# A change to a kernel

A Trainium2 kernel in Tile for eight cores. Each change is traced through the code before it is run; then its result is given, and at the end why.

## The inputs

From the reference program:

~~~python
D_MODEL = 1024
BATCH = 1
SEQ = 512
DEPTH = 2
HEAD_DIM = 64
MIX_WIDTH = D_MODEL
N_HEADS_TOTAL = MIX_WIDTH // HEAD_DIM
N_HEADS_DIFF = N_HEADS_TOTAL // 4
N_HEADS_DIL = (N_HEADS_TOTAL - N_HEADS_DIFF) // 2
N_HEADS_NA = N_HEADS_TOTAL - N_HEADS_DIFF - N_HEADS_DIL
DIFF_QK_DIM = HEAD_DIM // 2
DIL_PATTERNS = ((128, 1), (512, 4), (2048, 16))
GRID_W = 64
NA_KH = 8
NA_KW = 16
D_FF = 2816
CONV_W = 3
ROPE_THETA = 10000.0
Q_BLOCK = 128
EPS = 1e-6
NEG = -1e30
kernel_name = "hybrid_diff_dilated_neighborhood_encoder"
_drawn_inputs = setup_float32
def setup_float32(seed: int = 0) -> dict:
    key = jax.random.key(0)
    ks = jax.random.split(key, 16)
    D = D_MODEL
    def nrm(k, shape, s):
        return jax.random.normal(k, shape, jnp.float32) * s
    return {
        "x": nrm(ks[0], (BATCH, SEQ, D), 1.0),
        "c": nrm(ks[1], (BATCH, D), 1.0),
        "w_ada": nrm(ks[2], (DEPTH, D, 6 * D), 0.5 * D ** -0.5),
        "b_ada": nrm(ks[3], (DEPTH, 6 * D), 0.02),
        "g_attn": 1.0 + nrm(ks[4], (DEPTH, D), 0.02),
        "w_in": nrm(ks[5], (DEPTH, D, 3 * MIX_WIDTH), D ** -0.5),
        "diff_lambda": nrm(ks[6], (DEPTH, 4, DIFF_QK_DIM), 0.1),
        "diff_subln": 1.0 + nrm(ks[7], (DEPTH, HEAD_DIM), 0.02),
        "na_rpb": nrm(ks[8], (DEPTH, N_HEADS_NA, 2 * NA_KH - 1, 2 * NA_KW - 1), 0.1),
        "w_out": nrm(ks[9], (DEPTH, MIX_WIDTH, D), MIX_WIDTH ** -0.5),
        "g_ffn": 1.0 + nrm(ks[10], (DEPTH, D), 0.02),
        "w_up": nrm(ks[11], (DEPTH, D, 2 * D_FF), D ** -0.5),
        "conv_w": nrm(ks[12], (DEPTH, CONV_W, D_FF), CONV_W ** -0.5),
        "conv_b": nrm(ks[13], (DEPTH, D_FF), 0.02),
        "w_down": nrm(ks[14], (DEPTH, D_FF, D), D_FF ** -0.5),
        "g_final": 1.0 + nrm(ks[15], (D,), 0.02),
    }
def setup_float32(seed=0):
    import zlib
    import numpy as np
    out = dict(_drawn_inputs(seed))
    spreads = {}
    factors = {'g_attn': 8.0,
     'diff_lambda': 8.0,
     'diff_subln': 8.0,
     'na_rpb': 8.0,
     'g_ffn': 6.884,
     'conv_b': 8.0,
     'g_final': 2.849}
    for name, (base, spread) in spreads.items():
        noise = np.random.default_rng([zlib.crc32(name.encode()), seed]).standard_normal(out[name].shape)
        drawn = base * np.exp(spread * noise) if base else spread * noise
        out[name] = __import__('jax').numpy.asarray(drawn.astype(out[name].dtype))
    for name, factor in factors.items():
        out[name] = (out[name] * factor).astype(out[name].dtype)
    return out
def setup_inputs():
    return {k: jnp.asarray(v).astype(jnp.bfloat16) for k, v in setup_float32(0).items()}
~~~

## The kernel

This version passes the check below. Parts that the changes do not touch are left out, as marked.

~~~python
import math
import numpy as np
import concourse.bass as bass
from concourse import mybir
BF = mybir.dt.bfloat16
F16 = mybir.dt.float16
F32 = mybir.dt.float32
ALU = mybir.AluOpType
ACT = mybir.ActivationFunctionType
AX = mybir.AxisListType
NEG = -1e30
GROUPS = [list(range(8))]
EPS = 1e-6
FL = 1088
P_A = ((0, 240), (240, 512))
P_B = ((0, 256), (256, 512))
P_D = ((0, 240), (240, 512))
F_CUTS = (((0, 120), (120, 240)), ((240, 331), (331, 422), (422, 512)))
# ... lines 19 to 32 left out
def _tables():
# ... lines 34 to 68 left out
    st = np.clip(col - 8, 0, 48)
# ... lines 70 to 77 left out
def kernel(tc, ins, outs):
    nc = tc.nc
    pe, dve, act, pool, sp = nc.tensor, nc.vector, nc.scalar, nc.gpsimd, nc.sync
    tab_np, base_np, cm_np = _tables()
    it = nc.inline_tensor
    d_tab = it(tab_np.astype(np.float32), name="t_tab")
    d_base = it(_bf(base_np), name="t_base")
    d_cm = it(_bf(cm_np), name="t_cm")
    d_id = it(np.eye(128, dtype=np.float32), name="t_id")
    d_anti = it(_bf(np.eye(128)[::-1]), name="t_anti")
    pid = sp.partition_id()
    hiA = pid >> 2
    hiB = (pid + 2) >> 3
    import contextlib
    with contextlib.ExitStack() as st:
        wp = st.enter_context(tc.sbuf_pool(name="wts", bufs=1))
        wk = st.enter_context(tc.sbuf_pool(name="wrk", bufs=2))
        ps = st.enter_context(tc.psum_pool(name="ps", bufs=6))
        pt = st.enter_context(tc.psum_pool(name="pt", bufs=2))
        scr = [nc.dram_tensor(f"toep{l}", (2, 8, FL), BF, kind="Internal") for l in range(2)]
        def T(shape, dt, name, tag=None):
            return wp.tile(shape, dt, name=name, tag=tag or name)
        def W(shape, dt, tag, bufs=None):
# ... lines 101 to 159 stand in the diff
        pool.dma_start(out=subl[:], in_=ins["diff_subln"].rearrange("(o l) f -> o l f", o=1).to_broadcast([128, 2, 64]))
        pool.dma_start(out=vec[14:16], in_=ins["g_ffn"][:, :])
        pool.dma_start(out=vec[16:17], in_=ins["g_final"].rearrange("(a f) -> a f", a=1))
# ... lines 163 to 168 stand in the diff
        def load_rest(l):
            wout[l] = T([128, 8, 128], BF, f"wout{l}", "wout")
            wup[l] = T([128, 8, 2, 352], BF, f"wup{l}", "wup")
            wdn[l] = T([128, 3, 1024], BF, f"wdn{l}", "wdn")
            w = ins["w_out"][l]
            sp.dma_start(out=wout[l][0:64, 0:4], in_=w[0:256].rearrange("(r p) f -> p r f", p=64))
            sp.dma_start(out=wout[l][0:64, 4:8], in_=w[768:1024].rearrange("(r p) f -> p r f", p=64))
            sp.dma_start(out=wout[l][64:128, 0:8], in_=w[256:768].rearrange("(r p) f -> p r f", p=64))
            src = ins["w_up"][l].rearrange("(r p) (s e f) -> p r s e f", p=128, s=2, e=8)
            for s in range(2):
                sp.dma_start(out=wup[l][:, :, s], in_=src[:, :, s, bass.ds(pid, 1), :].rearrange("p r e f -> p r (e f)"))
            w = ins["w_down"][l]
            sp.dma_start(out=wdn[l][:, 0:2], in_=w[0:256].rearrange("(k p) f -> p k f", p=128))
            sp.dma_start(out=wdn[l][0:96, 2], in_=w[256:352])
# ... lines 183 to 188 stand in the diff
        dve.memset(ones_h[:], 1.0)
        ones_f = T([128, 128], F32, "ones_f")
        dve.memset(ones_f[:], 1.0)
        mhalf = T([128, 8], F32, "mhalf")
        dve.memset(mhalf[:], -0.5)
        cf, th = T([128, 8], F32, "cf"), T([128, 8], F32, "th")
        act.activation(th[:], c_sb[:], ACT.Tanh, scale=0.5)
        dve.tensor_scalar(cf[:], c_sb[:], 0.5, None, ALU.mult)
        cs = T([128, 2, 8], F16, "cs")
        csf = T([128, 8], F32, "csf")
        dve.scalar_tensor_tensor(csf[:], th[:], 1.0, cf[:], ALU.add, ALU.mult)
# ... lines 200 to 215 stand in the diff
            s2 = W([128, 12], F32, "ada2", 2)
            dve.tensor_copy(s2[:, 0:2 * len(chunks)], a[:, 0:2 * len(chunks)])
            for n_, i in enumerate(chunks):
                dve.scalar_tensor_tensor(mod[l][:, i:i + 1], s2[:, 2 * n_:2 * n_ + 1], vc[:, 6 * l + i:6 * l + i + 1], s2[:, 2 * n_ + 1:2 * n_ + 2], ALU.add, ALU.add)
                if i in (1, 4):
                    k = 0 if i == 1 else 1
                    dve.scalar_tensor_tensor(gsc[l][:, k:k + 1], mod[l][:, i:i + 1], 1.0, vc[:, 12 + 2 * k + l:13 + 2 * k + l], ALU.add, ALU.mult)
        def gather(dst, src, pat, stream):
            with tc.collective(replica_groups=GROUPS, shared_outs=[d[:] for d in dst], sems=len(dst), stream=stream) as cc:
                for d, s, p_, sem in zip(dst, src, pat, cc.sems):
# ... lines 226 to 246 stand in the diff
        rstd0 = T([128, 512], F32, "rstd0")
        drms0 = T([128, 4, 128], F16, "drms0")
        rp0 = mm()
        for t in range(4):
            dg_ = W([128, 128], F32, "dg32")
            dve.tensor_scalar(dg_[:], ident[:], rcol0[:, t:t + 1], None, ALU.mult)
            pe.matmul(rp0[:, 128 * t:128 * t + 128], lhsT=ones_f[:], rhs=dg_[:], start=True, stop=True)
            dve.tensor_scalar(drms0[:, t], id16[:], rms0[:, t:t + 1], None, ALU.mult)
        act.activation(rstd0[:], rp0[:], ACT.Copy)
# ... lines 256 to 263 left out
        cwc = T([128, 3, 8], F32, "cwc")
        X = T([128, 512], F32, "X")
        def small_consts():
            p = pt.tile([128, 4, 128], BF, tag="tp", name="tpv2")
# ... lines 268 to 289 left out
            p = pt.tile([128, 4, 128], BF, tag="tp", name="tpo")
# ... lines 291 to 294 left out
        def late_mods_a():
            ada(0, (2, 4, 3, 5))
            for i in (3, 4, 2, 5):
                load_ada(1, i)
        def late_mods_b():
            ada(1, (0, 1, 3, 4, 2, 5))
            shs = T([128, 3], F16, "shs")
            dve.tensor_copy(shs[:, 0:1], mod[0][:, 3:4])
            dve.tensor_copy(shs[:, 1:2], mod[1][:, 0:1])
            dve.tensor_copy(shs[:, 2:3], mod[1][:, 3:4])
            gather([shg], [shs], [AG], "s0")
        def ffn_bias(l):
            b = mm()
            for s in range(2):
                for k, (o, n) in enumerate(CHS):
                    for r in range(8):
                        pe.matmul(b[0:n, 3 * s + k:3 * s + k + 1], lhsT=wup[l][:, r, s, o:o + n], rhs=shg[:, r, 2 * l:2 * l + 1], start=r == 0, stop=r == 7)
            bgu = T([128, 6], F32, f"bgu{l}")
            nbg = T([128, 3], F32, f"nbg{l}")
            cb = T([128, 3], F32, f"cb{l}")
            cd = T([128, 9, 128], F16, f"cd{l}", "cd")
            g = T([128, 3, 514], F16, f"g{l}", "g")
            for k, (o, n) in enumerate(CHS):
                dve.tensor_copy(bgu[0:n, k:k + 1], b[0:n, k:k + 1])
                dve.tensor_copy(bgu[0:n, 3 + k:4 + k], b[0:n, 3 + k:4 + k])
                dve.tensor_scalar(nbg[0:n, k:k + 1], bgu[0:n, k:k + 1], -1.0, None, ALU.mult)
                dve.tensor_copy(g[0:n, k, 0:1], nbg[0:n, k:k + 1])
                dve.tensor_copy(g[0:n, k, 513:514], nbg[0:n, k:k + 1])
                ws = W([128, 1], F32, "wsum", 3)
# ... lines 324 to 330 stand in the diff
            for r in range(8):
                pe.matmul(b[:, 0:384], lhsT=sh(r).to_broadcast([128, 128]), rhs=win[l][:, r], start=r == 0, stop=r == 7)
            o = T([128, 384], F16, f"bqkv{l}", "bqkv")
            act.activation(o[:], b[:, 0:384], ACT.Copy)
            return o
        def rope(l, q, s0, s1, dst):
            n = s1 - s0
            dt = F32 if l == 0 else F16
            t1, t2 = W([128, 512], dt, "t1"), W([128, 512], dt, "t2")
            dve.tensor_tensor(t1[:, 0:n], q[:, s0:s1], cosr[:, s0:s1], ALU.mult)
            dve.tensor_tensor(t2[:, 0:n], q[:, s0:s1], sinr[:, s0:s1], ALU.mult)
            pe.matmul(dst[:, s0:s1], lhsT=(ident if l == 0 else id16)[:], rhs=t1[:, 0:n], start=True, stop=False)
            pe.matmul(dst[:, s0:s1], lhsT=rotT if l == 0 else rot16[:], rhs=t2[:, 0:n], start=False, stop=True)
        def vt(l, vq, rb, s0, s1):
            dve.tensor_tensor(vT[:, s0:s1], vq[:, s0:s1], rb, ALU.mult)
        def v_tiles(v):
            tp = pt.tile([128, 4, 128], F16, tag="tp", name="tpvt")
            for k in range(4):
                pe.transpose(tp[:, k], vT[:, 128 * k:128 * k + 128], id16[:])
            act.activation(v[:], tp[:], ACT.Copy)
        def attn_a(l, t, kst, qs):
            sl = slice(128 * t, 128 * t + 128)
            bo = 384 - 128 * t
            es = []
            nm = W([128, 3], F32, "nm", 4)
            sm = W([128, 3], F32, "sm", 4)
            for u in range(3):
                s = mm()
                slot = 0 if u < 2 else 1
                if u != 1:
                    pe.matmul(s[:], lhsT=anti[:], rhs=toep[l][:, slot, bo:bo + 512], start=True, stop=False)
                pe.matmul(s[:], lhsT=qs[u][:, sl], rhs=kst[slot][:], start=u == 1, stop=True)
                dve.tensor_reduce(nm[:, u:u + 1], s[:], AX.X, ALU.max, negate=True)
                e = W([128, 512], F16, "e", 7)
                act.activation(e[:], s[:], ACT.Exp, bias=nm[:, u:u + 1], accum_out=sm[:, u:u + 1])
                es.append(e)
            return es, sm
        def attn_b(l, t, st_, v, oT, off):
            es, sm = st_
            sl = slice(128 * t - off, 128 * t - off + 128)
            rc = W([128, 3], F32, "rc", 4)
            dve.reciprocal(rc[:], sm[:])
            d0, d1 = W([128, 128], F16, "d0", 3), W([128, 128], F16, "d1", 3)
            dve.tensor_scalar(d0[:], id16[:], rc[:, 0:1], None, ALU.mult)
            dve.tensor_scalar(d1[:], id16[:], rc[:, 1:2], lamn[:, l:l + 1], ALU.mult, ALU.mult)
            tb = pt.tile([128, 4, 128], F16, tag="tp", name="tpb")
# ... lines 377 to 379 left out
            dve.tensor_copy(pB[:], tb[:])
            ta = mm()
            for k in range(4):
                ks = slice(128 * k, 128 * k + 128)
                pe.matmul(ta[:, ks], lhsT=es[0][:, ks], rhs=d0[:], start=True, stop=False)
                pe.matmul(ta[:, ks], lhsT=es[1][:, ks], rhs=d1[:], start=False, stop=True)
            pA = W([128, 4, 128], F16, "pT", 4)
            act.activation(pA[:], ta[:].rearrange("p (a b) -> p a b", a=4), ACT.Copy)
            o = mm()
# ... lines 389 to 394 stand in the diff
            ss = W([128, 1], F32, "oss", 2)
            act.activation(sq[:], o[:, 0:64], ACT.Square, accum_out=ss[:])
            f1 = W([128, 1], F32, "f1", 2)
            dve.tensor_scalar(f1[:], ss[:], 1.0 / 64, EPS, ALU.mult, ALU.add)
            pool.tensor_tensor(f1[:], f1[:], mexp[:], ALU.pow)
            dve.scalar_tensor_tensor(o16[:, 0:64], o[:, 0:64], f1[:], gv[:, l], ALU.mult, ALU.mult)
            tp = pt.tile([128, 4, 128], F16, tag="tp", name="tpo2")
            pe.transpose(tp[:, 0], o16[:], id16[:])
            act.activation(oT[:, sl], tp[:, 0], ACT.Copy)
        def norm_send(l, kind, s0, s1, stream):
            n = s1 - s0
            nt = (n + 127) // 128
            nm = f"{l}{kind}{s0}"
# ... lines 408 to 443 stand in the diff
                dve.tensor_tensor(rm[:, 0:nt], ms[:, 0:nt], rc[:, 0:nt], ALU.mult)
# ... lines 445 to 452 stand in the diff
            dve.tensor_scalar(xg[:, 0:n], X[:, s0:s1], vc[:, 16:17], None, ALU.mult)
            xq = W([128, 272], BF, "xsq1")
            act.activation(xq[:, 0:n], X[:, s0:s1], ACT.Square)
            q, q2 = mm(), mm()
            fs32 = T([128, nt, 66], F32, f"fs{i}")
            fs = fs32[:].bitcast(F16)
            dve.memset(fs32[:], 0.0)
            for k, (a, b) in enumerate(cuts):
                a, b = a - s0, b - s0
                pe.transpose(q[0:b - a, 128 * k:128 * k + 128], xg[:, a:b], ident[:])
                pe.matmul(q2[0:b - a, k:k + 1], lhsT=xq[:, a:b], rhs=ones_b[:, 0:1], start=True, stop=True)
            for k, (a, b) in enumerate(cuts):
                m = b - a
                if k % 2:
                    act.activation(fs[0:m, k, 0:128], q[0:m, 128 * k:128 * k + 128], ACT.Copy)
                else:
                    dve.tensor_copy(fs[0:m, k, 0:128], q[0:m, 128 * k:128 * k + 128])
# ... lines 470 to 475 stand in the diff
            dve.tensor_reduce(ssf[:, 0:nt], fv[:, :, :, 64].rearrange("p r t -> p t r"), AX.X, ALU.add)
            dve.tensor_scalar(ssf[:, 0:nt], ssf[:, 0:nt], EPS, None, ALU.add)
            pool.tensor_tensor(rf[:, 0:nt], ssf[:, 0:nt], mhalf[:, 0:nt], ALU.pow)
            for k, (a, b) in enumerate(cuts):
                m = b - a
                ot = W([128, 8, 128], BF, "ot", 3)
                if k % 2:
                    act.activation(ot[0:m], fh[0:m, :, k, 0:128], ACT.Copy, scale=rf[0:m, k:k + 1])
                else:
                    dve.tensor_scalar(ot[0:m], fh[0:m, :, k, 0:128], rf[0:m, k:k + 1], None, ALU.mult)
                (sp, act)[k % 2].dma_start(out=outs[0][0, a:b, :], in_=ot[0:m].rearrange("p r f -> p (r f)"))
        pend = None
        vT = T([128, 512], F16, "vT")
        for l in range(2):
            v = T([128, 4, 128], F16, f"v{l}", "v")
            qs = [T([128, 512], F16, f"qs{l}{u}", f"qs{u}") for u in range(3)]
            if l == 0:
                sh0 = T([128, 8, 1], F16, "sh0")
# ... lines 494 to 562 stand in the diff
            def send_o(h):
                og[h] = T([128, 8, 256], F16, f"og{l}{h}", f"og{h}")
                gather([og[h]], [oT[h]], [AG], f"b{h}")
            def out_proj(h):
                s0, s1 = P_B[h]
                q = mm()
                for r in range(8):
# ... lines 570 to 612 stand in the diff
                    t_ = W([128, 272], F32, "tz", 3)
                    act.activation(t_[0:m, 0:nd], z[0:m, 0:nd], ACT.Tanh, bias=cb[0:m, k:k + 1])
                    zc = W([128, 272], F32, "zc", 3)
                    act.activation(zc[0:m, 0:nd], z[0:m, 0:nd], ACT.Identity, bias=cb[0:m, k:k + 1])
                    dve.scalar_tensor_tensor(t_[0:m, 0:nd], t_[0:m, 0:nd], 1.0, zc[0:m, 0:nd], ALU.add, ALU.mult)
                    dve.scalar_tensor_tensor(a[0:m, k, d0:d1], u[0:m, k, d0:d1], bgu[0:m, 3 + k:4 + k], t_[0:m, 0:nd], ALU.add, ALU.mult)
            def down(h):
                d0, d1 = P_D[h]
                nd = d1 - d0
                dp = T([128, 8, nd], F16, f"dp{l}{h}", ("wl", "wh")[h])
                for j in range(8):
                    q = mm()
                    for k, (o, m) in enumerate(CHS):
                        pe.matmul(q[:, 0:nd], lhsT=wdn[l][0:m, k, 128 * j:128 * j + 128], rhs=a[0:m, k, d0:d1], start=k == 0, stop=k == 2)
                    if j % 2:
                        act.activation(dp[:, j], q[:, 0:nd], ACT.Copy)
                    else:
                        dve.tensor_copy(dp[:, j], q[:, 0:nd])
                dg = T([128, 8, nd], F16, f"dg{l}{h}", ("dg0", "xT")[h])
                with tc.collective(replica_groups=GROUPS, shared_outs=[dg[:]], sems=1, stream=f"d{h}") as cc:
                    (sem,) = cc.sems
# ... lines 634 to 640 stand in the diff
                for r in range(8):
# ... lines 642 to 658 stand in the diff
~~~

## The check

Each version is built for the chip and then run in the instruction-level simulator with its race detector on. The run must end, and the outputs must be finite and agree with the reference within bounds. A version can fail by a data race, a semaphore race, a deadlock, NaN or inf, wrong values, a read of memory that it has not written, or a refusal by the build. The simulator fills memory that was never written with NaN and refuses most reads of bytes that still belong to an earlier tile. Tile gives a tile its slot at its first write; tiles of one tag take their slots in the order in which the code first writes them, while other ready work may be reordered; a deadlock over slots is found when the kernel is built. The race detector takes semaphore waits and drains, with what follows from them, as order. Queue order serves between TensorE's matmuls and transposes, except in the row-tile case below; on another engine it does not order a compute instruction's write after an earlier compute instruction's read, whatever the distance. It also counts as data races, when nothing orders them, two engines on one PSUM bank and 32-partition quadrant, reads included; two matmuls from different row tiles of one tiling mode into one bank and quadrant; and two Pool instructions in which different Q7 cores both read or both write the same 16 partitions, the cores being counted from each operand's start partition. A wait on an engine's compute instruction covers its earlier compute instructions. Most reads of SBUF or PSUM bytes last written under another tensor's name are refused, padding included.

## Change 1, to the kernel above

~~~diff
--- before.py
+++ after.py
@@ -101,59 +101,29 @@
             return wk.tile(shape, dt, tag=tag, name=tag, bufs=bufs)
         def mm(tag="mm"):
             return ps.tile([128, 512], F32, tag=tag, name=tag)
-        c_sb = T([128, 8], BF, "c_sb")
-        sp.dma_start(out=c_sb[:], in_=ins["c"][0, :].rearrange("(p j) -> p j", j=8))
         wada = [[None] * 6 for l in range(2)]
         def load_ada(l, i, q=sp):
             src = ins["w_ada"][l].rearrange("(p j) (s e f) -> p j s e f", j=8, s=6, e=8)
             wada[l][i] = wp.tile([128, 8, 128], BF, name=f"wada{l}{i}", tag="wada", bufs=8)
             q.dma_start(out=wada[l][i][:], in_=src[:, :, i, bass.ds(pid, 1), :].rearrange("p j e f -> p j (e f)"))
+        c_sb = T([128, 8], BF, "c_sb")
+        sp.dma_start(out=c_sb[:], in_=ins["c"][0, :].rearrange("(p j) -> p j", j=8))
+        x_n = T([128, 4, 1024], BF, "x_n", "big2")
+        def load_x(t, q):
+            q.dma_start(out=x_n[:, t], in_=ins["x"][0, t * 128:(t + 1) * 128, :])
         ident = T([128, 128], F32, "ident")
         act.dma_start(out=ident[:], in_=d_id[:, :])
+        load_x(0, act)
         vec = T([32, 128], BF, "vec")
         dve.memset(vec[:], 0.0)
         act.dma_start(out=vec[12:14], in_=ins["g_attn"][:, :])
         load_ada(0, 1)
+        load_ada(0, 0)
         sp.dma_start(out=vec[0:12], in_=ins["b_ada"].rearrange("l (s e f) -> (l s) e f", s=6, e=8)[:, bass.ds(pid, 1), :].rearrange("a e f -> a (e f)"))
-        load_ada(0, 0)
-        x_n = T([128, 4, 1024], BF, "x_n", "big2")
-        for t in range(4):
-            act.dma_start(out=x_n[:, t], in_=ins["x"][0, t * 128:(t + 1) * 128, :])
-        CHS = ((0, 128), (128, 128), (256, 96))
-        win = [T([128, 8, 384], BF, f"win{l}") for l in range(2)]
-        def load_win(l):
-            src = ins["w_in"][l].rearrange("(r p) f -> p r f", p=128)
-            qa, qb = 64 * pid, 64 * pid + 768 * hiB
-            offs = (qa + 1792 * hiA, 768 + qb, 256 + qa + 1920 * hiA, 1152 + qb, 512 + qa + 2048 * hiA, 1536 + qb)
-            for i in (2, 3, 0, 1, 4, 5):
-                o = nc.s_assert_within(offs[i], 0, 3008, skip_runtime_bounds_check_because="pid is in range(8), so every head offset lies in w_in")
-                sp.dma_start(out=win[l][:, :, 64 * i:64 * i + 64], in_=src[:, :, bass.ds(o, 64)])
-        load_win(0)
-        tabT = T([128, 1156], F32, "tabT")
-        sp.dma_start(out=tabT[:], in_=d_tab[bass.ds(pid, 1)].rearrange("e p f -> p (e f)"))
-        cosT, sinT, rotT, mskT = tabT[:, 0:512], tabT[:, 512:1024], tabT[:, 1024:1152], tabT[:, 1152:1156]
-        anti = T([128, 128], BF, "anti")
-        act.dma_start(out=anti[:], in_=d_anti[:, :])
-        cmT = T([128, 2, 896], BF, "cmT")
-        toep = [T([128, 2, 896], BF, f"toep{l}") for l in range(2)]
-        def scr_toep(l):
-            s = scr[l]
-            pool.dma_start(out=s[:, :, :], in_=d_base[:, :, :])
-            for dst, h0, n in ((s[1, 6:8], 0, 2), (s[0, 4:8], 2, 4)):
-                for h in range(n):
-                    pool.dma_start(
-                        out=dst[h:h + 1, 49:49 + 15 * 64].rearrange("h (a b) -> (h a) b", a=15)[:, 0:31],
-                        in_=ins["na_rpb"][l, h0 + h])
-        def load_toep(l):
-            for sl in range(2):
-                row = scr[l][sl, bass.ds(pid, 1), :]
-                sp.dma_start(out=toep[l][:, sl], in_=bass.AP(row.tensor, row.offset + 1, [[1, 128], [1, 896]]))
-            pool.tensor_tensor(toep[l][:], toep[l][:], cmT[:], ALU.add)
-        scr_toep(0)
-        sp.dma_start(out=cmT[:], in_=d_cm[bass.ds(pid, 1)].rearrange("e p s f -> p (e s) f"))
-        load_toep(0)
-        xo = T([128, 4, 128], BF, "xo")
-        sp.dma_start(out=xo[:], in_=ins["x"][0].rearrange("(t p) (e f) -> p t e f", p=128, e=8)[:, :, bass.ds(pid, 1), :].rearrange("p t e f -> p t (e f)"))
+        for t in (1, 2, 3):
+            load_x(t, sp)
+        for l in range(2):
+            pool.dma_start(out=scr[l][:, :, :], in_=d_base[:, :, :])
         dlam = T([128, 2, 128], BF, "dlam")
         pool.dma_start(out=dlam[:], in_=ins["diff_lambda"].rearrange("l a b -> l (a b)").rearrange("(o l) f -> o l f", o=1).to_broadcast([128, 2, 128]))
         subl = T([128, 2, 64], BF, "subl")
@@ -163,6 +133,39 @@
         cvec = T([8, 352], BF, "cvec")
         pool.dma_start(out=cvec[0:6], in_=ins["conv_w"].rearrange("l j f -> (l j) f"))
         pool.dma_start(out=cvec[6:8], in_=ins["conv_b"][:, :])
+        CHS = ((0, 128), (128, 128), (256, 96))
+        win = [T([128, 8, 384], BF, f"win{l}") for l in range(2)]
+        def load_win(l, which=(2, 3, 0, 1, 4, 5)):
+            src = ins["w_in"][l].rearrange("(r p) f -> p r f", p=128)
+            qa, qb = 64 * pid, 64 * pid + 768 * hiB
+            offs = (qa + 1792 * hiA, 768 + qb, 256 + qa + 1920 * hiA, 1152 + qb, 512 + qa + 2048 * hiA, 1536 + qb)
+            for i in which:
+                o = nc.s_assert_within(offs[i], 0, 3008, skip_runtime_bounds_check_because="pid is in range(8), so every head offset lies in w_in")
+                sp.dma_start(out=win[l][:, :, 64 * i:64 * i + 64], in_=src[:, :, bass.ds(o, 64)])
+        load_win(0, (2, 3, 0, 1))
+        tabT = T([128, 1156], F32, "tabT")
+        sp.dma_start(out=tabT[:], in_=d_tab[bass.ds(pid, 1)].rearrange("e p f -> p (e f)"))
+        cosT, sinT, rotT, mskT = tabT[:, 0:512], tabT[:, 512:1024], tabT[:, 1024:1152], tabT[:, 1152:1156]
+        load_win(0, (4, 5))
+        anti = T([128, 128], BF, "anti")
+        sp.dma_start(out=anti[:], in_=d_anti[:, :])
+        cmT = T([128, 2, 896], BF, "cmT")
+        toep = [T([128, 2, 896], BF, f"toep{l}") for l in range(2)]
+        def scr_toep(l):
+            s = scr[l]
+            for dst, h0, n in ((s[1, 6:8], 0, 2), (s[0, 4:8], 2, 4)):
+                sp.dma_start(
+                    out=dst[:, 49:49 + 15 * 64].rearrange("h (a b) -> h a b", a=15)[:, :, 0:31],
+                    in_=ins["na_rpb"][l, h0:h0 + n])
+        def load_toep(l):
+            for sl in range(2):
+                row = scr[l][sl, bass.ds(pid, 1), :]
+                sp.dma_start(out=toep[l][:, sl], in_=bass.AP(row.tensor, row.offset + 1, [[1, 128], [1, 896]]))
+        scr_toep(0)
+        sp.dma_start(out=cmT[:], in_=d_cm[bass.ds(pid, 1)].rearrange("e p s f -> p (e s) f"))
+        load_toep(0)
+        xo = T([128, 4, 128], BF, "xo")
+        sp.dma_start(out=xo[:], in_=ins["x"][0].rearrange("(t p) (e f) -> p t e f", p=128, e=8)[:, :, bass.ds(pid, 1), :].rearrange("p t e f -> p t (e f)"))
         for i in (2, 4, 3, 5):
             load_ada(0, i)
         wout, wup, wdn = [None] * 2, [None] * 2, [None] * 2
@@ -183,6 +186,7 @@
         load_rest(0)
         load_ada(1, 0)
         load_ada(1, 1)
+        st.enter_context(tc.manual_schedule(engines={mybir.EngineType.PE, mybir.EngineType.Activation, mybir.EngineType.DVE}))
         ones_b = T([128, 128], BF, "ones_b")
         dve.memset(ones_b[:], 1.0 / 1024)
         ones_h = T([128, 128], F16, "ones_h")
@@ -200,16 +204,33 @@
         dve.tensor_copy(cs[:, 0], csf[:])
         dve.tensor_tensor(cs[:, 1], csf[:], cs[:, 0], ALU.subtract)
         id16, idb = T([128, 128], F16, "id16"), T([128, 128], BF, "idb")
+        dve.tensor_copy(idb[:], ident[:])
         dve.tensor_copy(id16[:], ident[:])
-        dve.tensor_copy(idb[:], ident[:])
         vc = T([128, 32], F32, "vc")
-        p = pt.tile([128, 4, 128], BF, tag="tp", name="tpv")
-        pe.transpose(p[:, 0, 0:14], vec[0:14], idb[0:14, 0:14])
-        dve.tensor_copy(vc[:, 0:14], p[:, 0, 0:14])
+        def vec_cols():
+            p = pt.tile([128, 4, 128], BF, tag="tp", name="tpv")
+            pe.transpose(p[:, 0, 0:14], vec[0:14], idb[0:14, 0:14])
+            dve.tensor_copy(vc[:, 0:14], p[:, 0, 0:14])
+        xT = T([128, 8, 512], BF, "xT")
+        ms0, rcol0, rms0 = T([128, 4], F32, "ms0"), T([128, 4], F32, "rcol0"), T([128, 4], F32, "rms0")
+        def x_sq(t):
+            xsq = W([128, 1024], BF, "xsq", 1)
+            act.activation(xsq[:], x_n[:, t], ACT.Square, accum_out=ms0[:, t:t + 1])
+        def x_tr(t):
+            p = pt.tile([128, 8, 128], BF, tag="tp", name="tpx")
+            for r in range(8):
+                pe.transpose(p[:, r], x_n[:, t, 128 * r:128 * r + 128], idb[:])
+            if t == 3:
+                act.activation(xT[:, 0:4, 128 * t:128 * t + 128], p[:, 0:4], ACT.Copy)
+                dve.tensor_copy(xT[:, 4:8, 128 * t:128 * t + 128], p[:, 4:8])
+            else:
+                dve.tensor_copy(xT[:, :, 128 * t:128 * t + 128], p[:])
         mod = [T([128, 6], F32, f"mod{l}") for l in range(2)]
         gsc = [T([128, 2], F32, f"gsc{l}") for l in range(2)]
-        def ada(l, chunks):
+        def ada(l, chunks, before=None):
             a = mm()
+            if before:
+                before()
             for n_, i in enumerate(chunks):
                 for j in range(8):
                     pe.matmul(a[:, 2 * n_:2 * n_ + 2], lhsT=wada[l][i][:, j], rhs=cs[:, :, j], start=j == 0, stop=j == 7)
@@ -226,21 +247,19 @@
                     n = cc.remote_dma_broadcast_einops(d[:], s[:], remote_sem=sem, repeat=p_)
                     cc.wait_inc(sem, n, acquire=[d[:]])
         AG = "R p f -> S p R f"
-        ada(0, (1, 0))
+        x_tr(0)
+        x_sq(0)
+        ada(0, (1, 0), vec_cols)
         m0, m0g = T([128, 2], F32, "m0"), T([128, 8, 2], F32, "m0g")
         dve.tensor_copy(m0[:, 0:1], gsc[0][:, 0:1])
         dve.tensor_copy(m0[:, 1:2], mod[0][:, 0:1])
         gather([m0g], [m0], [AG], "s0")
-        xT = T([128, 8, 512], BF, "xT")
-        for r in range(8):
-            p = pt.tile([128, 4, 128], BF, tag="tp", name="tpx")
-            for t in range(4):
-                pe.transpose(p[:, t], x_n[:, t, 128 * r:128 * r + 128], idb[:])
-            dve.tensor_copy(xT[:, r], p[:].rearrange("p a b -> p (a b)"))
-        ms0, rcol0, rms0 = T([128, 4], F32, "ms0"), T([128, 4], F32, "rcol0"), T([128, 4], F32, "rms0")
-        for t in range(4):
-            xsq = W([128, 1024], BF, "xsq", 1)
-            act.activation(xsq[:], x_n[:, t], ACT.Square, accum_out=ms0[:, t:t + 1])
+        x_tr(1)
+        x_sq(1)
+        x_tr(2)
+        x_sq(2)
+        x_sq(3)
+        x_tr(3)
         dve.tensor_scalar(ms0[:], ms0[:], 1.0 / 1024, EPS, ALU.mult, ALU.add)
         pool.tensor_tensor(rcol0[:], ms0[:], mhalf[:, 0:4], ALU.pow)
         dve.tensor_tensor(rms0[:], ms0[:], rcol0[:], ALU.mult)
@@ -324,7 +343,7 @@
                 dve.tensor_reduce(ws[0:n], cwc[0:n, k, 3 * l:3 * l + 3], AX.X, ALU.add)
                 dve.scalar_tensor_tensor(cb[0:n, k:k + 1], ws[0:n], bgu[0:n, k:k + 1], cwc[0:n, k, 6 + l:7 + l], ALU.mult, ALU.add)
                 for j in range(3):
-                    pool.tensor_scalar(cd[0:n, 3 * k + j, :], id16[0:n], cwc[0:n, k, 3 * l + j:3 * l + j + 1], None, ALU.mult)
+                    act.activation(cd[0:n, 3 * k + j, :], id16[0:n], ACT.Copy, scale=cwc[0:n, k, 3 * l + j:3 * l + j + 1])
             return bgu, cb, cd, g
         def qkv_bias(l, sh):
             b = mm()
@@ -389,6 +408,9 @@
             for s, pT in ((1, pB), (0, pA)):
                 for k in range(4):
                     pe.matmul(o[:, 64 * s:64 * s + 64], lhsT=pT[:, k], rhs=v[:, k, 64 * s:64 * s + 64], start=k == 0, stop=k == 3)
+            return o, rc, sl, oT
+        def attn_c(l, st_):
+            o, rc, sl, oT = st_
             o16 = W([128, 128], F16, "o16", 2)
             act.activation(o16[:, 64:128], o[:, 64:128], ACT.Copy, scale=rc[:, 2:3])
             sq = W([128, 64], F32, "osq", 2)
@@ -408,36 +430,33 @@
             gi = 0 if kind == "a" else 1
             y = T([128, n], F16, "y" + nm, f"y{kind}{s0}")
             dve.tensor_scalar(y[:], X[:, s0:s1], gsc[l][:, gi:gi + 1], None, ALU.mult)
+            yg, sg = T([128, 8, n], F16, "yg" + nm, f"yg{s0}" if kind == "f" else ("og0" if s0 == 0 else "og1")), T([128, 8, nt], F32, "sg" + nm, f"sg{kind}{s0}")
+            gather([yg], [y], [AG], stream)
             sq = W([128, 272], BF, "xsq1")
             act.activation(sq[:, 0:n], X[:, s0:s1], ACT.Square)
-            q = mm()
-            s_ = T([128, nt], F32, "ss" + nm, f"ss{kind}{s0}")
-            nf = n // 128
-            if n % 128:
-                dve.memset(s_[:], 1.0)
-            for j in range(nt):
-                m = min(128, n - 128 * j)
-                pe.matmul(q[0:m, j:j + 1], lhsT=sq[:, 128 * j:128 * j + m], rhs=ones_b[:, 0:1], start=True, stop=True)
-            dve.tensor_copy(s_[:, 0:nf], q[:, 0:nf])
-            if n % 128:
-                dve.tensor_copy(s_[0:n % 128, nf:nt], q[0:n % 128, nf:nt])
-            yg, sg = T([128, 8, n], F16, "yg" + nm, f"yg{s0}" if kind == "f" else ("og0" if s0 == 0 else "og1")), T([128, 8, nt], F32, "sg" + nm, f"sg{kind}{s0}")
-            gather([yg, sg], [y, s_], [AG, AG], stream)
-            return yg, sg
-        def norm_recv(sg, n, rms):
+            def stats():
+                q = mm()
+                s_ = T([128, nt], F32, "ss" + nm, f"ss{kind}{s0}")
+                nf = n // 128
+                if n % 128:
+                    pool.memset(s_[:], 1.0)
+                for j in range(nt):
+                    m = min(128, n - 128 * j)
+                    pe.matmul(q[0:m, j:j + 1], lhsT=sq[:, 128 * j:128 * j + m], rhs=ones_b[:, 0:1], start=True, stop=True)
+                dve.tensor_copy(s_[:, 0:nf], q[:, 0:nf])
+                if n % 128:
+                    dve.tensor_copy(s_[0:n % 128, nf:nt], q[0:n % 128, nf:nt])
+                gather([sg], [s_], [AG], stream + "s")
+            return yg, sg, stats
+        def norm_cols(sg, n, rms):
             nt = (n + 127) // 128
             ms, rc = W([128, 4], F32, "msr", 3), W([128, 4], F32, "rcs", 3)
             dve.tensor_reduce(ms[:, 0:nt], sg[:].rearrange("p r t -> p t r"), AX.X, ALU.add)
             dve.tensor_scalar(ms[:, 0:nt], ms[:, 0:nt], EPS, None, ALU.add)
             pool.tensor_tensor(rc[:, 0:nt], ms[:, 0:nt], mhalf[:, 0:nt], ALU.pow)
-            b = mm()
+            dg_ = W([128, 3, 128], F16, "dg16", 2)
             for j in range(nt):
-                m = min(128, n - 128 * j)
-                dg_ = W([128, 128], F16, "dg16", 3)
-                dve.tensor_scalar(dg_[:], id16[:], rc[:, j:j + 1], None, ALU.mult)
-                pe.matmul(b[:, 128 * j:128 * j + m], lhsT=ones_h[:], rhs=dg_[:, 0:m], start=True, stop=True)
-            rb = W([128, 272], F32, "rb", 2)
-            act.activation(rb[:, 0:n], b[:, 0:n], ACT.Copy)
+                dve.tensor_scalar(dg_[:, j], id16[:], rc[:, j:j + 1], None, ALU.mult)
             dr = None
             if rms:
                 rm = W([128, 4], F32, "rmr", 3)
@@ -445,8 +464,16 @@
                 dr = W([128, 3, 128], F16, "drm", 2)
                 for j in range(nt):
                     dve.tensor_scalar(dr[:, j], id16[:], rm[:, j:j + 1], None, ALU.mult)
-            return rb, dr
-        def finish_piece(i, s0, s1, cuts, stream):
+            return dg_, dr
+        def norm_rows(dg_, n):
+            b = mm()
+            for j in range(0, n, 128):
+                m = min(128, n - j)
+                pe.matmul(b[:, j:j + m], lhsT=ones_h[:], rhs=dg_[:, j // 128, 0:m], start=True, stop=True)
+            rb = W([128, 272], F32, "rb", 2)
+            act.activation(rb[:, 0:n], b[:, 0:n], ACT.Copy)
+            return rb
+        def finish_send(i, s0, s1, cuts, stream):
             n = s1 - s0
             nt = len(cuts)
             xg = W([128, 272], F32, "xgf", 2)
@@ -470,6 +497,9 @@
                 dve.tensor_copy(fs32[0:m, k, 64:65], q2[0:m, k:k + 1])
             fg32 = T([128, 8, nt * 66], F32, f"fg{i}", ("yg0", "yg256")[i])
             gather([fg32], [fs32[:].rearrange("p a b -> p (a b)")], [AG], stream)
+            return fg32, nt, cuts
+        def finish_recv(st_):
+            fg32, nt, cuts = st_
             fv = fg32[:].rearrange("p r (t f) -> p r t f", t=nt)
             fh = fg32[:].bitcast(F16).rearrange("p r (t f) -> p r t f", t=nt)
             rf, ssf = W([128, 3], F32, "rf", 2), W([128, 3], F32, "ssf", 2)
@@ -494,69 +524,81 @@
                 dve.tensor_copy(sh0[:], m0g[:, :, 1:2])
                 wh = T([128, 8, 384], F16, "wh")
                 wl = T([128, 8, 256], F16, "wl")
-                for i in (1, 0):
+                def w_split(i):
                     cs_ = slice(128 * i, 128 * i + 128)
                     for r in range(8):
-                        dve.tensor_scalar(wh[:, r, cs_], win[0][:, r, cs_], m0g[:, r, 0:1], None, ALU.mult)
-                        dve.scalar_tensor_tensor(wl[:, r, cs_], win[0][:, r, cs_], m0g[:, r, 0:1], wh[:, r, cs_], ALU.mult, ALU.subtract)
-                for r in range(8):
-                    act.activation(wh[:, r, 256:384], win[0][:, r, 256:384], ACT.Copy, scale=m0g[:, r, 0:1])
-                bb = qkv_bias(0, lambda r: sh0[:, r])
-                pq = [None] * 3
-                for i in (1, 0, 2):
-                    q = pq[i] = mm()
+                        if r == 0 and i == 1:
+                            dve.tensor_scalar(wh[:, r, cs_], win[0][:, r, cs_], m0g[:, r, 0:1], None, ALU.mult)
+                        else:
+                            act.activation(wh[:, r, cs_], win[0][:, r, cs_], ACT.Copy, scale=m0g[:, r, 0:1])
+                        if i < 2:
+                            dve.scalar_tensor_tensor(wl[:, r, cs_], win[0][:, r, cs_], m0g[:, r, 0:1], wh[:, r, cs_], ALU.mult, ALU.subtract)
+                def proj(i):
+                    q = mm()
                     for r in range(8):
                         pe.matmul(q[:], lhsT=wh[:, r, 128 * i:128 * i + 128], rhs=xT[:, r], start=r == 0, stop=False)
                         if i < 2:
                             pe.matmul(q[:], lhsT=wl[:, r, 128 * i:128 * i + 128], rhs=xT[:, r], start=False, stop=False)
                     pe.matmul(q[:], lhsT=bb[:, 128 * i:128 * i + 128], rhs=drms0[:].rearrange("p a b -> p (a b)"), start=False, stop=True)
-                kr = mm()
-                rope(0, pq[1], 0, 512, kr)
+                    return q
                 kst = [T([128, 512], F16, f"kst{l}{s}", f"kst{s}") for s in range(2)]
-                act.activation(kst[0][0:64], kr[0:64], ACT.Copy)
-                dve.tensor_tensor(kst[0][64:128], kr[0:64], kst[0][0:64], ALU.subtract)
-                act.activation(kst[1][64:128], kr[64:128], ACT.Copy)
-                dve.tensor_tensor(kst[1][0:64], kr[64:128], kst[1][64:128], ALU.subtract)
-                qr = mm()
-                for s0, s1 in P_B:
-                    rope(0, pq[0], s0, s1, qr)
+                def q_piece(s0, s1):
+                    rope(0, qp, s0, s1, qr)
                     for u in range(3):
                         a_, b_ = (slice(0, 64), slice(64, 128)) if u < 2 else (slice(64, 128), slice(0, 64))
                         dve.tensor_scalar(qs[u][a_, s0:s1], qr[a_, s0:s1], mskT[a_, u:u + 1], None, ALU.mult)
                         act.activation(qs[u][b_, s0:s1], qr[a_, s0:s1], ACT.Copy, scale=mskT[a_, u:u + 1])
-                vt(0, pq[2], rstd0[:], 0, 512)
-                v_tiles(v)
-                small_consts()
+                w_split(1)
+                bb = qkv_bias(0, lambda r: sh0[:, r])
+                kp = proj(1)
+                w_split(0)
+                qp = proj(0)
+                dve.tensor_tensor(toep[0][:], toep[0][:], cmT[:], ALU.add)
+                kr, qr = mm(), mm()
+                rope(0, kp, 0, 512, kr)
+                w_split(2)
+                act.activation(kst[0][0:64], kr[0:64], ACT.Copy)
+                act.activation(kst[1][64:128], kr[64:128], ACT.Copy)
+                dve.tensor_tensor(kst[0][64:128], kr[0:64], kst[0][0:64], ALU.subtract)
+                dve.tensor_tensor(kst[1][0:64], kr[64:128], kst[1][64:128], ALU.subtract)
+                q_piece(*P_B[0])
+                vp = proj(2)
+                vt(0, vp, rstd0[:], 0, 512)
+                def heads_rest():
+                    v_tiles(v)
+                    q_piece(*P_B[1])
             else:
                 bb = qkv_bias(1, lambda r: shg[:, r, 1:2])
                 pq = [mm() for i in range(3)]
-                kr, qr = mm(), mm()
                 k16 = T([128, 512], F16, "k16", "kst0")
                 kst = [k16, k16]
-                for (s0, s1), (yg, sg) in zip(P_A, pend):
+                for h_, (s0, s1) in enumerate(P_A):
+                    yg, sg = pend[h_]
                     n = s1 - s0
-                    rb, dr = norm_recv(sg, n, True)
+                    dg_, dr = norm_cols(sg, n, True)
+                    for i in (1, 0, 2):
+                        for r in range(8):
+                            pe.matmul(pq[i][:, s0:s1], lhsT=win[1][:, r, 128 * i:128 * i + 128], rhs=yg[:, r], start=r == 0, stop=False)
+                    rb = norm_rows(dg_, n)
                     pool.tensor_tensor(cosr[:, s0:s1], cosT[:, s0:s1], rb[:, 0:n], ALU.mult)
                     pool.tensor_tensor(sinr[:, s0:s1], sinT[:, s0:s1], rb[:, 0:n], ALU.mult)
                     for i in (1, 0, 2):
-                        for r in range(8):
-                            pe.matmul(pq[i][:, s0:s1], lhsT=win[1][:, r, 128 * i:128 * i + 128], rhs=yg[:, r], start=r == 0, stop=False)
                         for j in range(0, n, 128):
                             m = min(128, n - j)
                             pe.matmul(pq[i][:, s0 + j:s0 + j + m], lhsT=bb[:, 128 * i:128 * i + 128], rhs=dr[:, j // 128, 0:m], start=False, stop=j + 128 >= n)
-                        if i == 1:
-                            rope(1, pq[1], s0, s1, kr)
-                            act.activation(k16[:, s0:s1], kr[:, s0:s1], ACT.Copy)
-                        elif i == 0:
-                            rope(1, pq[0], s0, s1, qr)
-                            for u in range(3):
-                                if u == 1:
-                                    act.activation(qs[u][:, s0:s1], qr[:, s0:s1], ACT.Copy, scale=mskT[:, u:u + 1])
-                                else:
-                                    dve.tensor_scalar(qs[u][:, s0:s1], qr[:, s0:s1], mskT[:, u:u + 1], None, ALU.mult)
-                        else:
-                            vt(1, pq[2], rb[:, 0:n], s0, s1)
-                v_tiles(v)
+                    kr = mm()
+                    rope(1, pq[1], s0, s1, kr)
+                    act.activation(k16[:, s0:s1], kr[:, s0:s1], ACT.Copy)
+                    qr = mm()
+                    rope(1, pq[0], s0, s1, qr)
+                    dve.tensor_scalar(qs[0][:, s0:s1], qr[:, s0:s1], mskT[:, 0:1], None, ALU.mult)
+                    act.activation(qs[1][:, s0:s1], qr[:, s0:s1], ACT.Copy, scale=mskT[:, 1:2])
+                    dve.tensor_scalar(qs[2][:, s0:s1], qr[:, s0:s1], mskT[:, 2:3], None, ALU.mult)
+                    vt(1, pq[2], rb[:, 0:n], s0, s1)
+                    if h_ == 0:
+                        absorb1()
+                def heads_rest():
+                    v_tiles(v)
             oT = [T([128, 256], F16, f"oT{l}{h}", f"oT{h}") for h in range(2)]
             og = [None, None]
             yc = [None, None]
@@ -570,43 +612,31 @@
                     pe.matmul(q[:, 0:256], lhsT=wout[l][:, r], rhs=og[h][:, r], start=r == 0, stop=r == 7)
                 dve.scalar_tensor_tensor(X[:, s0:s1], q[:, 0:256], mod[l][:, 2:3], X[:, s0:s1], ALU.mult, ALU.add)
                 yc[h] = norm_send(l, "f", s0, s1, f"c{h}")
-            s_ = attn_a(l, 0, kst, qs)
-            s1_ = attn_a(l, 1, kst, qs)
-            attn_b(l, 0, s_, v, oT[0], 0)
-            if l == 0:
-                late_mods_a()
-            s_ = attn_a(l, 2, kst, qs)
-            attn_b(l, 1, s1_, v, oT[0], 0)
-            send_o(0)
-            if l == 0:
-                late_mods_b()
-            s1_ = attn_a(l, 3, kst, qs)
-            attn_b(l, 2, s_, v, oT[1], 256)
-            bgu, cb, cd, g = ffn_bias(l)
-            attn_b(l, 3, s1_, v, oT[1], 256)
-            out_proj(0)
-            send_o(1)
-            if l == 0:
-                load_win(1)
-                scr_toep(1)
-                load_toep(1)
             u = T([128, 3, 512], F16, f"u{l}", "u")
             a = T([128, 3, 512], F16, f"a{l}", "a")
-            def up(h):
+            def up_mm(h, ks):
                 s0, s1 = P_B[h]
-                yg, sg = yc[h]
-                rb, _ = norm_recv(sg, 256, False)
-                for k, (o, m) in enumerate(CHS):
+                yg = yc[h][0]
+                qq = []
+                for k in ks:
+                    o, m = CHS[k]
                     for s in range(2):
                         q = mm()
                         for r in range(8):
                             pe.matmul(q[0:m, 0:256], lhsT=wup[l][:, r, s, o:o + m], rhs=yg[:, r], start=r == 0, stop=r == 7)
-                        dst = g[0:m, k, 1 + s0:1 + s1] if s == 0 else u[0:m, k, s0:s1]
-                        dve.tensor_tensor(dst, q[0:m, 0:256], rb[0:m, 0:256], ALU.mult)
-            def glu(h):
+                        qq.append((q, k, s))
+                return qq
+            def up_ev(h, qq, rb):
+                s0, s1 = P_B[h]
+                for q, k, s in qq:
+                    m = CHS[k][1]
+                    dst = g[0:m, k, 1 + s0:1 + s1] if s == 0 else u[0:m, k, s0:s1]
+                    dve.tensor_tensor(dst, q[0:m, 0:256], rb[0:m, 0:256], ALU.mult)
+            def glu(h, ks=(0, 1, 2)):
                 d0, d1 = P_D[h]
                 nd = d1 - d0
-                for k, (o, m) in enumerate(CHS):
+                for k in ks:
+                    o, m = CHS[k]
                     z = mm()
                     for j in range(3):
                         pe.matmul(z[0:m, 0:nd], lhsT=cd[0:m, 3 * k + j, 0:m], rhs=g[0:m, k, d0 + j:d1 + j], start=j == 0, stop=j == 2)
@@ -634,7 +664,7 @@
                     k = cc.remote_dma_broadcast_einops(dg[:], dp[:], remote_sem=sem, rearrange="R p S f -> S p R f")
                     cc.wait_inc(sem, k, acquire=[dg[:]])
                 return dg
-            def absorb(h, dg):
+            def absorb(h, dg, l=l):
                 d0, d1 = P_D[h]
                 nd = d1 - d0
                 q = mm()
@@ -642,17 +672,65 @@
                     pe.matmul(q[:, 0:nd], lhsT=id16[:], rhs=dg[:, r], start=r == 0, stop=r == 7)
                 dve.scalar_tensor_tensor(X[:, d0:d1], q[:, 0:nd], mod[l][:, 5:6], X[:, d0:d1], ALU.mult, ALU.add)
                 if l == 0:
-                    return norm_send(1, "a", d0, d1, f"a{h}")
-                finish_piece(h, d0, d1, F_CUTS[h], f"f{h}")
-            up(0)
+                    yg, sg, stats = norm_send(1, "a", d0, d1, f"a{h}")
+                    stats()
+                    return yg, sg
+                return finish_send(h, d0, d1, F_CUTS[h], f"f{h}")
+            a0 = attn_a(l, 0, kst, qs)
+            if l == 0:
+                small_consts()
+            heads_rest()
+            a1 = attn_a(l, 1, kst, qs)
+            b0 = attn_b(l, 0, a0, v, oT[0], 0)
+            if l == 0:
+                late_mods_a()
+            a2 = attn_a(l, 2, kst, qs)
+            attn_c(l, b0)
+            b1 = attn_b(l, 1, a1, v, oT[0], 0)
+            a3 = attn_a(l, 3, kst, qs)
+            attn_c(l, b1)
+            send_o(0)
+            b2 = attn_b(l, 2, a2, v, oT[1], 256)
+            if l == 0:
+                late_mods_b()
+            attn_c(l, b2)
+            b3 = attn_b(l, 3, a3, v, oT[1], 256)
+            out_proj(0)
+            attn_c(l, b3)
+            send_o(1)
+            yc[0][2]()
+            bgu, cb, cd, g = ffn_bias(l)
+            if l == 0:
+                load_win(1)
+                scr_toep(1)
+                load_toep(1)
+                dve.tensor_tensor(toep[1][:], toep[1][:], cmT[:], ALU.add)
+            q0 = up_mm(0, (0,))
+            dg_, _ = norm_cols(yc[0][1], 256, False)
+            rb = norm_rows(dg_, 256)
+            up_ev(0, q0, rb)
+            q0 = up_mm(0, (1,))
             out_proj(1)
+            up_ev(0, q0, rb)
+            q0 = up_mm(0, (2,))
+            yc[1][2]()
+            up_ev(0, q0, rb)
             glu(0)
+            q0 = up_mm(1, (0,))
+            dg_, _ = norm_cols(yc[1][1], 256, False)
+            rb = norm_rows(dg_, 256)
+            up_ev(1, q0, rb)
             dg0 = down(0)
-            up(1)
+            up_ev(1, up_mm(1, (1,)), rb)
+            up_ev(1, up_mm(1, (2,)), rb)
+            glu(1)
             r0 = absorb(0, dg0)
-            glu(1)
             dg1 = down(1)
             if l == 0:
                 load_rest(1)
-            r1 = absorb(1, dg1)
-            pend = [r0, r1]
+                pend = [r0, None]
+                def absorb1(dg1=dg1, absorb=absorb):
+                    pend[1] = absorb(1, dg1)
+            else:
+                finish_recv(r0)
+                finish_recv(absorb(1, dg1))
~~~

### Trace

1. Hunks in order.
 - Loads: `load_x`; x_n slices 1 to 3 move to sp; both scr bases go on pool early; `load_win` takes `which`; `scr_toep` uses one 3-D DMA per head group on sp; the toep add leaves pool.
 - `tc.manual_schedule` covers PE, Activation, DVE.
 - `vec_cols`, `x_sq`, `x_tr` (a "tp" tile of [128,8,128] BF); `ada` takes `before`.
 - cd moves from pool to act.
 - `attn_b` is split into `attn_b`/`attn_c`, with o and rc carried across.
 - `norm_send` returns `stats` and uses two collectives; `norm_recv` becomes `norm_cols`/`norm_rows`; the dg16 tag grows to [128,3,128].
 - `finish_piece` is split.
 - Layer 0 and layer 1 heads are reordered; `absorb1` runs inside layer 1; the FFN is interleaved.

2. Are the DRAM bytes of scr right? `pool.dma_start(out=scr[l][:, :, :], in_=d_base...)` fills everything, then `dst[:, 49:49 + 15 * 64]` viewed as [h,15,64] and cut to 31 receives `na_rpb[l, h0:h0+n]` of shape [n,15,31]. With n=2 and n=4 the shapes agree. Old and new views name the same addresses: head h, offset 49+64a+b. The base write is issued before `scr_toep` in the program, and Tile derives the write-after-write semaphore. Per the Trainium skill's DMA page, two DMAs on one queue are not ordered in completion, so the sp write followed by the sp read in `load_toep` also needs a semaphore; Tile tracks it as it tracks any pair on one tensor. No dtype cast occurs, so sp may issue these.

3. Does each attention read see toep plus cmT? `dve.tensor_tensor(toep[0][:], toep[0][:], cmT[:], ALU.add)` stands before `attn_a(l, 0, ...)`. For layer 1 the same line with toep[1] follows `load_toep(1)`, before layer 1. Both operands are BF in SBUF, starting at partition 0, which DVE may read.

4. Startup. `idb` is copied before `x_tr(0)`. A tpx tile is 8*128*2 = 2048 bytes, exactly one bank. Eight transposes fill p[:, 0..7]; nothing accumulates. Result: xT[:, r, 128t+..] from x_n[:, t, 128r..], the same mapping as before. At t=3, act reads p[:, 0:4] and DVE p[:, 4:8] of one bank: a collision if simultaneous, as the skill's PSUM page says for reads against reads. Tile serializes two engines on one bank of a tensor, and that closes it. `xsq` has one slot, written only on act; ms0 columns 0 to 3 are all written before the `tensor_scalar` on ms0.

5. Does `ada(0, (1, 0), vec_cols)` read vc too early? `before()` runs right after `a = mm()`, writing vc[:, 0:14]; the use is vc 6l+i at most 1, and 12+l = 12. Later `ada(0,(2,4,3,5))` needs vc[14], whose source is vec[14:16]; the columns past 14 come from `small_consts`, partly left out, called after a0 and before `late_mods_a`. Order kept. `lamn` and `gv`, if made there, are first read in `attn_b`/`attn_c`, after `small_consts`.

6. With a fixed order on three engines, does any slot request wait on a later release? PSUM "mm" has six slots, drawn from a free pool.
 - Layer 0: qp, kr, qr live, plus vp: 4. At a0, qp and qr remain (kr and vp were read), plus three scores: 5. heads_rest writes qr's second half, no new tile, and then both are free.
 - attn_b/attn_c: o carried over a2's three scores: 4; b3's o with out_proj's q: 2.
 - FFN: q0 holds two, with norm_rows, out_proj or stats one more: 3.
 - Layer 1, first half: pq three, b, kr, qr: 6 at most, and b is read by `rb` earlier. absorb1 then takes q, and stats another, after kr and qr were evacuated: 4 or 5 with pq.
 
 Could pq's early allocation trap a ring order? The allocator is a pool of free slots, so freed b, kr and qr slots serve.

7. SBUF tags under that order. "e" has 7: a0, a1 make 6; attn_b(0) frees three before a2; attn_b(1) frees three before a3. rc (4 slots) has at most two live. "xsq1" has 2: the sq of out_proj(0) lives until `yc[0][2]()`, which comes before out_proj(1). dg16 and drm have 2, each consumed in the same half. "wada" has 8: eight loads, then four more after ada(0,...) frees four. Growth is 768 bytes for dg16, small.

8. Layer 0 heads: `bb`, `qp`, `qr` are closed over; each is assigned before its first call. w_split(1) writes wh[:, 0..7, 128:256] and wl; proj(1) reads exactly these. w_split(0), then proj(0); w_split(2) writes columns 256:384 only, then proj(2) with i=2 skips wl. Scale `m0g[:, r, 0:1]` is an F32 [128,1] pointer, legal on act. attn_a(0) reads qs[:, 0:128], written by q_piece(0,256); a2 reads 256:384, after heads_rest.

9. Layer 1 accumulation. For each half, r=0 starts pq[i][:, s0:s1], the bb matmuls follow with start=False. Does anything clear the open bits? The three pq tiles are in three banks; norm_rows writes a fourth. The second half's start clears bits over the whole bank, but the first half, columns 0:240, is already summed and is not added to again. Its data stay. n=240 gives j=0 and 128 with m=128 and 112; n=272 gives m=128, 128, 16. dr rows beyond m come from sg rows that were set to 1.0, so they are finite.

10. s_ is now preset by `pool.memset(s_[:], 1.0)` and then overwritten by DVE copies. Cross-engine write after write: Tile tracks it. For n=272, q[0:16, 2:3] is written by the third matmul and copied only on 16 rows. For "f", n=256, nt=2, all rows are copied without a memset. The sg gather starts after both copies.

11. Deferred absorb: `def absorb(h, dg, l=l)` freezes l=0, and `absorb1(dg1=dg1, absorb=absorb)` freezes the function, so mod[0] and the norm_send branch are used in layer 1. It runs at h_==0's end and fills pend[1] before `pend[h_]` with h_=1 reads it. X[:, 240:512] is thus updated before layer 1's out_proj(0) touches 0:256. Its yg takes tag og1, free since out_proj(1); layer 1's og1 comes after the second projection. dg1 on tag xT is read by absorb1 before layer 1's dg1 claims it.

12. FFN reach: glu(0) reads g columns 0 to 241, that is x up to 240, inside up's 0:256, all three k done. Column 0 and 513 come from ffn_bias. glu(1) reads 240 to 513, after all up_ev(1). down(0) reads a[..., 0:240], written by glu(0). fg32 on yg0 is claimed in absorb(0), after every up_mm(0); on yg256 after up_mm(1).

13. cd on act: `scale=cwc[0:n, ...]`, id16 input, F16 output, partition 0 start: legal. cd and g of layer 1 follow layer 0's glu(1) in program order.

14. Collectives: two streams per norm rather than one with two semaphores. All cores run one program, so issue order matches. Whether the builder limits stream names, or how it places `wait_inc` under a manual schedule, is not printed; the Trainium skill does not say.

15. Weighing: no printed line gives a missing write, a wrong index or a slot cycle. The riskiest new access is absorb1's PSUM tile inside the first half of layer 1, where three pq banks are held; it is closed by kr and qr being read out before `absorb1()`. The remaining doubt is a deadlock under the fixed order with the new collectives. The forecast is a pass.

Verdict before the run: it passes the check (chance of passing: 75 in 100).

### Result

The version passed the check.

## Why change 1 passed

A near version read memory that it had not written, or went out of bounds:

~~~text
concourse.bass_interp.WorkerFailure: Worker process crashed during simulation: 1 (exit code 1), 2 (exit code 1), 3 (exit code 1), 4 (exit code 1), 5 (exit code 1), 6 (exit code 1), 7 (exit code 1), 8 (exit code 1)
Worker 1 raised RuntimeError: Attempt to read data for sbuf tensor lamn_324 (id: 67) accessed memory that's uninitialized
(The other workers' errors are in this exception's `raised`, and on stderr.)
~~~

From that version to this one:

~~~diff
--- before.py
+++ after.py
@@ -678,9 +678,10 @@
                 return finish_send(h, d0, d1, F_CUTS[h], f"f{h}")
             a0 = attn_a(l, 0, kst, qs)
+            if l == 0:
+                small_consts()
             heads_rest()
             a1 = attn_a(l, 1, kst, qs)
             b0 = attn_b(l, 0, a0, v, oT[0], 0)
             if l == 0:
-                small_consts()
                 late_mods_a()
             a2 = attn_a(l, 2, kst, qs)
~~~

The place that the near version broke is the position of `small_consts()` relative to `attn_b`. In the new order layer 0 runs `a0 = attn_a(l, 0, kst, qs)`, then `small_consts()`, then `heads_rest()`, and only later `b0 = attn_b(l, 0, a0, v, oT[0], 0)`. That `attn_b` reads `lamn[:, l:l + 1]` as a scalar operand when it builds `d1`.

The near version called `small_consts()` after that first `attn_b`. Its run stopped with "sbuf tensor lamn_324 (id: 67) accessed memory that's uninitialized". Moving the call is the only difference between the two, so `lamn` is filled by `small_consts()`, although the filling lines are left out.

The rule comes from the checker: most reads of bytes never written are refused, that of `lamn` here included. Tile derives a dependency from accesses already traced, so a write traced after the read cannot feed it. No semaphore and no manual schedule repairs that order.

The same call precedes `late_mods_a()`, whose `ada` reads column 14 of `vc`, and precedes `attn_c`, which reads `gv`. In the earlier kernel the call stood at the end of the layer 0 heads block, ahead of every `attn_b`.

The trace in hindsight. Step 5 decided it: it placed `small_consts` after a0 and named `lamn`, first read in `attn_b`. That `small_consts` writes `lamn` was a supposition there ("if made there"), resting on left-out lines; the near version's message settles it.

No step is contradicted by the printed lines. Step 6's "b is read by `rb` earlier" holds for the tile that `norm_rows` names `b`: the Copy into `rb` reads it, and `kr` is written only after `rope` has used `cosr` and `sinr`, which are made from `rb`. Beside pq only `kr` and `qr` can then be live, 5 tiles, within the step's bound of "6 at most".

Step 9's "dr rows beyond m come from sg rows that were set to 1.0" holds too: only the last block has such rows, and there `s_` keeps the 1.0 of its memset. For n=240 that is rows 112 to 127, for n=272 rows 16 to 127.

The pass settles step 14's doubt for the simulator; the chip was not run.

To carry over. When a change splits or reorders helper functions in a Tile kernel, list for each helper the constants it reads and check that the call which writes them is traced before the first read.
